# A change to a kernel

A Trainium2 kernel in raw Bass. Each change is traced through the code before it is run; then its result is given, and at the end why.

## The inputs

From the reference program:

~~~python
D_MODEL = 1024
BATCH = 1
SEQ = 512
DEPTH = 2
GRID_W = 64
CTX_LEN = 256
N_MIXERS = 2
NORM_EPS = 1e-6
MLA_HEADS = 8
QK_NOPE = 128
QK_ROPE = 64
V_DIM = 128
Q_LORA = 256
KV_LORA = 128
MLA_WIDTH = MLA_HEADS * V_DIM
MLA_IN_WIDTH = Q_LORA + KV_LORA + QK_ROPE + MLA_WIDTH
ROPE_AXIS_DIM = QK_ROPE // 2
ROPE_THETA = 10000.0
Q_BLOCK = 128
FOURIER_WIDTH = D_MODEL
FOURIER_GROUPS = 8
FOURIER_GROUP_DIM = FOURIER_WIDTH // FOURIER_GROUPS
N_MLA_LAYERS = (DEPTH + 1) // 2
N_FOURIER_LAYERS = DEPTH // 2
ADA_STD = 0.5 * D_MODEL ** -0.5
DEPTH_2 = 1
MOBA_HEADS = 8
MOBA_HEAD_DIM = 64
MOBA_BLOCK = 256
MOBA_TOPK = 3
MOBA_Q_CHUNK = 32
GLA_HEADS = 4
GLA_DK = D_MODEL // 2 // GLA_HEADS
GLA_DV = D_MODEL // GLA_HEADS
GLA_GATE_RANK = 16
GLA_GATE_TAU = 16.0
GLA_CHUNK = 64
T5_BUCKETS = 32
T5_MAX_DIST = 128
D_FF = 4 * D_MODEL
EPS = 1e-6
MOBA_WIDTH = MOBA_HEADS * MOBA_HEAD_DIM
GLA_K_WIDTH = GLA_HEADS * GLA_DK
GLA_V_WIDTH = GLA_HEADS * GLA_DV
D_IN = sum(IN_SPLIT_SIZES)
def setup_inputs(seed=0):
    out = dict(first_inputs(seed))
    for name, value in second_inputs(seed + 1).items():
        if name != "x":
            out[name + "_2"] = value
    return out
def setup_inputs(seed=0):
    import zlib
    import numpy as np
    out = dict(_drawn_inputs(seed))
    spreads = {}
    factors = {'ctx': 7.263,
     'norm_g': 8.0,
     'b_ada': 3.451,
     'mla_g_qa': 8.0,
     'mla_g_kva': 8.0,
     'moba_q_norm_g_2': 8.0,
     'moba_k_norm_g_2': 8.0,
     'gla_gate_bias_2': 4.037,
     'gla_out_norm_g_2': 3.493,
     't5_bias_2': 3.232}
    for name, (base, spread) in spreads.items():
        noise = np.random.default_rng([zlib.crc32(name.encode()), seed]).standard_normal(out[name].shape)
        drawn = base * np.exp(spread * noise) if base else spread * noise
        out[name] = jnp.asarray(drawn.astype(out[name].dtype))
    for name, factor in factors.items():
        out[name] = (out[name] * factor).astype(out[name].dtype)
    return out
~~~

## The kernel

This version passes the check below. Parts that the changes do not touch are left out, as marked.

~~~python
import math
from contextlib import ExitStack
import numpy as np
import concourse.bass as bass
from concourse import mybir
P = 128
T = 512
TC = 256
TK = T + TC
D = 1024
KC = D // P
TT = T // P
EPS = 1e-6
NEG = -1e30
HEADS = 8
# ... lines 16 to 23 left out
MH = 8
MD = 64
BUCKETS = 32
MAX_DIST = 128
TOEP = T + P
GH = 4
DK = 128
DV = 256
RANK = 16
# ... lines 33 to 40 stand in the diff
for _n, _r in VECS:
    ROW[_n] = sum(r for _, r in VECS[:len(ROW)])
NROWS = sum(r for _, r in VECS)
def shape_constants():
    out = {}
    out["identity"] = np.eye(P, dtype=np.float32)
    pick = np.zeros((P, 224), np.float32)
# ... lines 48 to 85 left out
        self.sem, self.base, self.k = sem, 0, 0
# ... lines 87 to 95 left out
def build(nc, d):
# ... lines 97 to 101 left out
    with ctx:
        KB = 1024
        BASE = 16512
        def at(name, kb, shape, dt=f32):
            return nc.alloc_sbuf_tensor_at(name, shape, dt, offset=BASE + int(kb * KB))
        def sem(name):
            return ctx.enter_context(nc.semaphore(name))
        HT = at("residual", 0, [P, KC, T])
        UH = at("u_hi", 16, [P, KC, T], f32r)
        UL = at("u_lo", 32, [P, KC, T], f32r)
        RAW = at("w_raw", 48, [P, 2, KC * P])
        WH = at("w_hi", 56, [P, 4, KC * P], f32r)
        WL = at("w_lo", 72, [P, 4, KC * P], f32r)
        YH = at("y_hi", 88, [P, KC, T], f32r)
        YL = at("y_lo", 104, [P, KC, T], f32r)
        SG = at("gated", 120, [P, KC, T])
# ... lines 118 to 120 left out
        ONES = at("ones", 153, [P, P])
        COLS = at("cols", 153.5, [P, P])
        ADAL = [at(f"ada_lat{n}", 154 + 0.125 * n, [P, 24]) for n in range(2)]
        ADAC = at("ada_ctx", 154.25, [P, 16])
        MULL = [at(f"mul_lat{n}", 154.375 + 0.0625 * n, [P, KC]) for n in range(2)]
        MULC = at("mul_ctx", 154.5, [P, KC])
        CACT = at("c_act", 154.5625, [P, KC, 2])
        RSC = at("row_rstd", 154.6875, [P, 8])
        NMAX = at("neg_max", 154.75, [P, 4])
        PSUM_ = at("prob_sum", 154.8125, [P, 4])
        EPST = at("eps", 154.875, [P, 1])
# ... lines 132 to 136 left out
        SQ = at("squares", 160, [P, 2, T])
        E = at("stage", 164, [P, 2, T])
# ... lines 139 to 186 left out
        LWR = at("low_raw", 176, [P, KC, P])
        LWH, LWL = at("low_hi", 180, [P, KC, P], f32r), at("low_lo", 184, [P, KC, P], f32r)
        GLO = at("g_low", 188, [RANK, T])
        GUP = at("gate_up", 190, [RANK, T])
        MN = at("log_decay", 192, [P, GH, T])
        RST = at("chunk_starts", 202, [P, T])
        BT = at("decay_sum", 96, [P, GH, T])
        GQK = at("gqk", 168, [P, 4, T])
        SALL = at("states", 176, [P, NCH - 1, DV])
        SH, SL = at("states_hi", 183, [P, NCH - 1, DV], f32r), at("states_lo", 190, [P, NCH - 1, DV], f32r)
        KDH, KDL = at("kdec_hi", 197, [P, TT, DK], f32r), at("kdec_lo", 199, [P, TT, DK], f32r)
        AMH, AML = at("attn_hi", 201, [P, T], f32r), at("attn_lo", 203, [P, T], f32r)
# ... lines 199 to 205 stand in the diff
            return PB[:, b * T + o:b * T + o + n]
        def kv_bank(c):
            return bank(4 + 2 * (c % 2) + c // 4, DV, (c // 2) % 2 * DV)
        def f(ap):
            return ap.bitcast(f32)
        raw_full = [sem(f"raw_full{s}") for s in range(2)]
        hi_done = sem("w_hi_done")
        lo_done = sem("w_lo_done")
        tile_done = sem("tile_done")
# ... lines 215 to 249 left out
        o_mm, o_e, o_hi, o_lo = sem("pv_mm"), sem("o_gated"), sem("o_hi"), sem("o_lo")
# ... lines 251 to 267 left out
        M0 = TT * HEADS
        gm_s, bm_e = sem("gate_moba"), sem("branch_moba")
        s_low = sem("low_loaded")
        l_hi, l_lo, l_mm, l_cp, l_up = sem("low_hi_done"), sem("low_lo_done"), sem("low_mm"), sem("low_copied"), sem("gate_up_mm")
        l_abs, l_min, l_ln, b_done = sem("gate_abs"), sem("gate_min"), sem("gate_log"), sem("decay_done")
        g_raw, gv_hi, gv_lo = sem("gqk_copied"), sem("gv_hi_done"), sem("gv_lo_done")
        g_ex, g_e, g_hi, g_lo = sem("exp_done"), sem("qk_decayed"), sem("qk_hi_done"), sem("qk_lo_done")
        kd_d, kd_x, kd_e, kd_t = sem("kdec_exponent"), sem("kdec_exp"), sem("kdec_done"), sem("kdec_turned")
        kd_hi, kd_lo = sem("kdec_hi_done"), sem("kdec_lo_done")
# ... lines 277 to 283 stand in the diff
        toep = nc.dram_tensor("bias_scratch", (MH, P, TOEP), f32)
        OUT = at("out_rows", 16, [P, TT, D])
        block = ctx.enter_context(nc.Block())
        def raw_count(t0, i, j, per=4):
            return 16 * (t0 // 2 + j // 2 + 1) + (0 if i is None else 8 * per * i)
        def tile_no(t0, i, j, per=4):
            return t0 + j if i is None else per * i + (t0 + j)
# ... lines 291 to 300 left out
        def _(sp):
# ... lines 302 to 318 left out
            def load_tile(t0, i, j, src, k, per=4):
                if t0 or j >= 2:
                    sp.wait_ge(lo_done, tile_no(t0 - 1, i, j, per))
                sp.dma_start(RAW[:, j % 2, :].rearrange("p (k n) -> p k n", k=k), src.rearrange("(k p) n -> p k n", p=P))\
                    .then_inc(raw_full[j % 2], 16)
            def load(t0, n, w, c0):
                if n == 1:
                    for j in range(4):
                        load_tile(t0, None, j, w[:, c0 + j * P:c0 + (j + 1) * P], KC)
                else:
                    with sp.Fori(0, n) as i:
                        for j in range(4):
                            load_tile(t0, i, j, w[:, bass.ds(4 * P * i + (c0 + j * P), P)], KC)
# ... lines 332 to 346 left out
            for r in range(8):
                if r >= 2:
                    sp.wait_ge(ada_used, r - 1)
                if r == 3:
                    gate_tile(2)
                    gate_tile(3)
                    sp.wait_ge(tile_done, 4)
# ... lines 354 to 356 left out
            def head_weights(i):
                for j in range(4):
                    sp.wait_ge(lo_done, tile_no(HD - 1, i, j))
# ... lines 360 to 369 left out
            sp.wait_ge(o_lo, HEADS)
# ... lines 371 to 377 left out
            mw, kw, vw = MH * MD, GH * DK, GH * DV
            sp.wait_ge(f_lo, KC)
            sp.wait_ge(bias_out, 16)
            sp.dma_start(BIAS[:], bass.AP(toep, P - 1, [[TOEP - 1, P], [P * TOEP, MH], [1, T]])).then_inc(s_bias, 16)
            load(MV, 1, w, 2 * mw)
            with sp.Fori(0, 2) as i:
                for j in range(4):
                    load_tile(MQ, i, j, w[:, bass.ds(2 * P * i + (mw * (j // 2) + P * (j % 2)), P)], KC, 8)
                for j in range(4):
                    load_tile(MQ + 4, i, j, w[:, bass.ds(4 * P * i + (3 * mw + 2 * kw + vw + RANK + vw + P * j), P)], KC, 8)
            for j in range(4):
                load_tile(BM, None, j, d["w_branch_moba_2"][:, 2 * P * j:2 * P * (j + 1)], 4)
            sp.wait_ge(o_lo, HEADS + MH)
            sp.dma_start(CMASK[:], d["chunk_causal"]).then_inc(s_mask, 16)
            low = 3 * mw + 2 * kw + vw
            sp.dma_start(LWR[:], w[:, low:low + P].rearrange("(k p) n -> p k n", p=P)).then_inc(s_low, 16)
# ... lines 394 to 403 stand in the diff
            def quarter(i):
                for b in range(8):
                    c = slice(D * 3 + P * b, D * 3 + P * (b + 1)) if i is None else bass.ds(D * i + P * b, P)
                    load_tile(FF + 48 * (i is None) + (b // 4) * 4, i, b % 4, d["w_up_2"][:, c], KC, 16)
                for b in range(8):
                    r = slice(D * 3, D * 4) if i is None else bass.ds(D * i, D)
                    load_tile(FF + 48 * (i is None) + 8 + (b // 4) * 4, i, b % 4, d["w_down_2"][r, P * b:P * (b + 1)], KC, 16)
# ... lines 411 to 417 left out
            sp.wait_ge(out_s, 16 * TT)
        @block.gpsimd
        def _(pool):
            def split_lo(t0, i, j, per=4):
                pool.wait_ge(hi_done, tile_no(t0 + 1, i, j, per))
                pool.tensor_tensor(WL[:, j, :], RAW[:, j % 2, :], f(WH[:, j, :]), ALU.subtract).then_inc(lo_done, 1)
# ... lines 424 to 427 left out
            def add_square(n, c, slot):
                pool.wait_ge(norm["sq"], so_far(n, "sq") + c + 1)
                pool.wait_ge(norm["acc"], so_far(n, "acc") + c + 2)
                pool.tensor_tensor(ACC[:], ACC[:], SQ[:, slot, :], ALU.add).then_inc(norm["acc"], 1)
# ... lines 432 to 470 left out
            with pool.Fori(0, 2) as i:
                for j in range(4):
                    split_lo(MQ + 4, i, j, 8)
                pool.wait_ge(q_lo, 4 * i + 4)
                for n in range(2):
                    for dst, src in ((VSH, VH), (VSL, VL)):
                        pool.tensor_copy(dst[:, n, :, :], f(src[:, :, bass.ds(2 * P * i + n * P, P)])).then_inc(vs_done, 1)
                for j in range(4):
                    split_lo(MQ + 8, i, j, 8)
            for j in range(4):
# ... lines 481 to 494 stand in the diff
                    split_lo(BG + 4, i, j)
            pool.wait_ge(norm["rstd"], so_far(2, "rstd") + 1)
            clear_sum(3)
            with pool.Fori(0, 2) as i:
                for j in range(4):
                    c = 4 * i + j
                    add_square(3, c, j % 2)
                    pool.wait_ge(norm["h"], so_far(3, "h") + c + 1)
                    split_lo(WO + 4, i, j)
            def quarter(i):
                t0 = FF + 48 * (i is None)
# ... lines 506 to 514 left out
        def _(act):
            def split_hi(t0, i, j, per=4):
                act.wait_ge(raw_full[j % 2], raw_count(t0, i, j, per))
                act.activation(WH[:, j, :], RAW[:, j % 2, :], ACT.Copy).then_inc(hi_done, 1)
            act.wait_ge(cols_done, 1)
            for n in range(2):
                act.activation(CACT[:, :, n], COLS[:, 8 * n:8 * n + 8], ACT.Silu).then_inc(cact_done, 1)
# ... lines 522 to 527 left out
            for m in range(TC // P):
                act.wait_ge(row_ss, TT + m)
                act.activation(JUNK[:], CTOK[:, m, :], ACT.Square, accum_out=RSC[:, TT + m:TT + m + 1]).then_inc(row_ss, 1)
            act.wait_ge(row_ss, 6)
            act.wait_ge(ones_set, 3)
            act.activation(RSC[:, 0:6], RSC[:, 0:6], ACT.Sqrt, scale=1.0 / D, bias=EPST[:]).then_inc(row_ss, 1)
# ... lines 534 to 541 left out
            for n in range(2 * KC):
                c, lat = n % KC, n < KC
                act.wait_ge(u0_e, n + 1)
                act.activation(UH[:, c, :] if lat else UCH[:, c, :], E[:, n % 2, 0:T if lat else TC], ACT.Copy).then_inc(u0_hi, 1)
# ... lines 546 to 577 left out
            with act.Fori(0, 2) as i:
# ... lines 579 to 597 left out
                def exps(j, q):
                    n = 16 * i + (4 * j + q)
                    act.wait_ge(s_max, n + 1)
                    act.activation(PA[:, q % 2, :], PB[:, (4 + 2 * (q % 2)) * T:(4 + 2 * (q % 2)) * T + TK], ACT.Exp, scale=MLA_SCALE,
                                   bias=NMAX[:, q % 2:q % 2 + 1], accum_out=PSUM_[:, q % 2:q % 2 + 1]).then_inc(s_exp, 1)
# ... lines 603 to 715 left out
            with act.Fori(0, 2) as i:
                def gate(j, b):
                    act.wait_ge(tile_done, tile_no(MQ + 5, i, j, 8))
                    act.activation(MX[:, 4 * i + j, :], bank(b), ACT.Copy).then_inc(gm_s, 1)
                    split_hi(MQ + 8, i, j, 8)
                act.wait_ge(o_lo, 4 * i + HEADS)
                for j in range(4):
                    act.wait_ge(tile_done, tile_no(MQ + 1, i, j, 8))
                    if j >= 2:
                        act.wait_ge(q_ss, 4 * i + (j - 1))
                    act.activation(SQ[:, j % 2, :], bank(j), ACT.Square).then_inc(q_sq, 1)
                    split_hi(MQ + 4, i, j, 8)
                act.wait_ge(q_ss, 4 * i + 4)
                act.activation(RROW[:], bank(4), ACT.Sqrt, scale=1.0 / MD, bias=EPST[:]).then_inc(q_rt, 1)
                gate(0, 6)
                for j in range(4):
                    act.wait_ge(q_e, 4 * i + (j + 1))
                    act.activation(QKH[:, j, :], E[:, j % 2, :], ACT.Copy).then_inc(q_hi, 1)
# ... lines 734 to 743 left out
                def output(m):
                    rows = slice(MD * (m % 2), MD * (m % 2 + 1))
                    act.wait_ge(o_mm, 4 * i + (HEADS + m + 1))
                    act.activation(YH[rows, 2 * i + m // 2, :], bank(m % 2)[rows, :], ACT.Copy).then_inc(o_hi, 1)
# ... lines 748 to 758 left out
                    turned(m, 2)
                    if m < 3:
                        exps(m + 1, 1)
                    turned(m, 3)
                    if m % 2 == 0:
                        gate(2 + m // 2, 2 + m // 2)
                output(3)
            for c in range(KC):
                act.activation(MX[:, c, :], MX[:, c, :], ACT.Sigmoid).then_inc(gm_s, 1)
            for j in range(4):
                act.wait_ge(tile_done, BM + j + 1)
                split_hi(GK, None, j)
            act.wait_ge(s_low, 32)
            act.activation(LWH[:], LWR[:], ACT.Copy).then_inc(l_hi, 1)
            act.wait_ge(l_mm, 1)
            act.activation(GLO[:], bank(4)[0:RANK, :], ACT.Copy).then_inc(l_cp, 1)
            gb = ROW["gate_bias"]
            for h in range(GH):
                act.wait_ge(l_min, h + 1)
                act.activation(BT[:, h, :], bank(h), ACT.Abs, bias=COLS[:, gb + h:gb + h + 1]).then_inc(l_abs, 1)
            act.wait_ge(l_abs, GH)
# ... lines 780 to 829 stand in the diff
                    c = 4 * i + j
                    act.wait_ge(tile_done, tile_no(BG + 1, i, j))
                    split_hi(BG + 4, i, j)
                    act.wait_ge(x_e, c + 1)
                    act.activation(UH[:, c, :], E[:, j % 2, :], ACT.Copy).then_inc(x_hi, 1)
            square_steps(3, WO)
            root(3, 4)
            u_hi(3)
            def quarter(i):
                t0 = FF + 48 * (i is None)
                at8 = lambda k: 24 + k if i is None else 8 * i + k
                for b in range(8):
                    j = b % 4
                    act.wait_ge(tile_done, tile_no(t0 + (b // 4) * 4 + 1, i, j, 16))
                    if b >= 2:
                        act.wait_ge(f_ylo, at8(b - 1))
                    act.activation(E[:, b % 2, :], bank(j), ACT.Relu).then_inc(f_r, 1)
                    split_hi(t0 + (b // 4) * 4 + 4, i, j, 16)
                    act.wait_ge(f_r, at8(b + 1))
                    act.activation(YH[:, b, :], E[:, b % 2, :], ACT.Square).then_inc(f_sq, 1)
                act.wait_ge(f_ylo, at8(8))
                for b in range(8 if i is not None else 4):
                    j = b % 4
                    act.wait_ge(tile_done, tile_no(t0 + 8 + (b // 4) * 4 + 1, i, j, 16))
# ... lines 854 to 861 left out
        def _(v):
            steps = Steps(link_s)
            def link(ins):
                ins.then_inc(link_s, 1)
                steps.k += 1
                v.wait_ge(link_s, steps.now())
            v.memset(ONES[:], 1.0).then_inc(ones_set, 1)
            v.memset(EPST[:], EPS).then_inc(ones_set, 1)
            v.memset(RSC[:], 0.0).then_inc(ones_set, 1)
            v.wait_ge(cols_t, 1)
            v.tensor_copy(COLS[:, 0:NROWS], bank(7, NROWS)).then_inc(cols_done, 1)
# ... lines 873 to 877 left out
            for m in range(TT):
                v.tensor_scalar(XTOK[:, m, :], XTOK[:, m, :], RSC[:, m:m + 1], None, ALU.mult).then_inc(x_scaled, 1)
            for m in range(TC // P):
                v.tensor_scalar(CTOK[:, m, :], CTOK[:, m, :], RSC[:, TT + m:TT + m + 1], None, ALU.mult).then_inc(x_scaled, 1)
# ... lines 882 to 892 left out
            for n in range(2 * KC + 1):
                if n < 2 * KC:
                    c, lat = n % KC, n < KC
                    mul, add = (MULL[0], ADAL[0]) if lat else (MULC, ADAC)
# ... lines 897 to 914 left out
            def modulation(r):
# ... lines 916 to 920 left out
                for k in range(1, KC):
                    ins = v.scalar_tensor_tensor(acc, w[:, k, :], CACT[:, k, 0:1], acc, ALU.mult, ALU.add)
# ... lines 923 to 948 left out
            with v.Fori(0, 2) as i:
# ... lines 950 to 965 left out
                def scale(j, q):
# ... lines 967 to 1113 left out
            with v.Fori(0, 2) as i:
# ... lines 1115 to 1117 left out
                def normed(j):
                    v.wait_ge(q_sp, 4 * i + (j + 1))
                    if j >= 2:
                        v.wait_ge(q_lo, 4 * i + (j - 1))
                    v.tensor_scalar(E[:, j % 2, :], bank(j), QGAIN[:] if j < 2 else COLS[:, ROW["k_norm"]:ROW["k_norm"] + 1], None, ALU.mult)\
                        .then_inc(q_g, 1)
                    v.wait_ge(q_g, 4 * i + (j + 1))
                    v.tensor_tensor(E[:, j % 2, :], bank(5 - j % 2), E[:, j % 2, :], ALU.mult).then_inc(q_e, 1)
                def low(j):
                    v.wait_ge(q_hi, 4 * i + (j + 1))
                    v.tensor_tensor(QKL[:, j, :], E[:, j % 2, :], f(QKH[:, j, :]), ALU.subtract).then_inc(q_lo, 1)
# ... lines 1129 to 1141 left out
                def scale(m, q):
# ... lines 1143 to 1145 left out
                    v.tensor_scalar(MP[:, x, 0:w], MP[:, x, 0:w], NMAX[:, x:x + 1], None, ALU.mult).then_inc(s_scaled, 1)
                def turned(m, q):
                    v.wait_ge(t_hi, 16 * i + (M0 + 4 * m + q + 1))
                    s = slice(q * P, (q + 1) * P)
                    v.tensor_tensor(MTL[:, 0:q + 1, s], bank(6 + q % 2, (q + 1) * P).rearrange("p (k n) -> p k n", n=P),
                                    f(MTH[:, 0:q + 1, s]), ALU.subtract).then_inc(t_lo, 1)
                def output(m):
                    rows = slice(MD * (m % 2), MD * (m % 2 + 1))
                    v.wait_ge(o_hi, 4 * i + (HEADS + m + 1))
                    v.tensor_tensor(YL[rows, 2 * i + m // 2, :], bank(m % 2)[rows, :], f(YH[rows, 2 * i + m // 2, :]), ALU.subtract)\
                        .then_inc(o_lo, 1)
# ... lines 1157 to 1159 left out
                for m in range(4):
# ... lines 1161 to 1169 left out
                        top(m + 1, 0)
                    scale(m, 3)
                    turned(m, 2)
                    if m < 3:
                        top(m + 1, 1)
                        scale(m + 1, 0)
                    turned(m, 3)
                output(3)
            steps.leave(2)
            for j in range(4):
                v.wait_ge(tile_done, BM + j + 1)
                v.wait_ge(gm_s, KC + 2 * j + 2)
                v.tensor_tensor(MX[:, 2 * j, :], MX[:, 2 * j, :], bank(j), ALU.mult)
                v.tensor_tensor(MX[:, 2 * j + 1, :], MX[:, 2 * j + 1, :], bank(4 + j), ALU.mult).then_inc(bm_e, 1)
            v.wait_ge(l_hi, 1)
            v.tensor_tensor(LWL[:], LWR[:], f(LWH[:]), ALU.subtract).then_inc(l_lo, 1)
            link(v.memset(RST[:], 1.0))
            link(v.memset(RST[:].rearrange("p (n c) -> p n c", c=CH)[:, :, 0:1], 0.0))
            v.memset(AMF[:], 0.0).then_inc(on_done, 1)
            gb = ROW["gate_bias"]
            for h in range(GH):
                v.wait_ge(l_up, h + 1)
                v.tensor_scalar(MN[:, h, :], bank(h), COLS[:, gb + h:gb + h + 1], 0.0, ALU.add, ALU.min).then_inc(l_min, 1)
            v.wait_ge(l_ln, 1)
            v.wait_ge(l_min, GH)
            link(v.tensor_tensor(MN[:], MN[:], BT[:], ALU.subtract))
            for h in range(GH):
                v.tensor_tensor_scan(BT[:, h, :], RST[:], MN[:, h, :], 0.0, ALU.mult, ALU.add).then_inc(b_done, 1)
# ... lines 1198 to 1222 stand in the diff
                                      CMASK[:].unsqueeze(1).to_broadcast([P, TT, P]),
                                      bank(0).rearrange("p (k n) -> p k n", n=P)).then_inc(am_f, 1)
                    v.wait_ge(am_hi, n + 1)
# ... lines 1226 to 1262 stand in the diff
            steps.leave(2)
            with v.Fori(0, 2) as i:
                for j in range(4):
                    c = 4 * i + j
                    v.wait_ge(tile_done, tile_no(WO + 1, i, j))
                    v.tensor_tensor(HT[:, c, :], bank(j), HT[:, c, :], ALU.add).then_inc(norm["h"], 1)
            u_split(3, ROW["norm2"])
            def quarter(i):
                t0 = FF + 48 * (i is None)
                at8 = lambda k: 24 + k if i is None else 8 * i + k
                for b in range(8):
# ... lines 1274 to 1276 left out
                    v.tensor_tensor(YL[:, b, :], SQ[:, b % 2, :], f(YH[:, b, :]), ALU.subtract).then_inc(f_ylo, 1)
                for b in range(8):
                    v.wait_ge(tile_done, tile_no(t0 + 8 + (b // 4) * 4 + 1, i, b % 4, 16))
                    v.tensor_tensor(HT[:, b, :], bank(b % 4), HT[:, b, :], ALU.add).then_inc(f_h, 1)
# ... lines 1281 to 1286 left out
        def _(pe):
            def three(out, ah, al, bh, bl, first, last):
                pe.matmul(out, ah, bh, start=first, stop=False)
                pe.matmul(out, ah, bl, start=False, stop=False)
                return pe.matmul(out, al, bh, start=False, stop=last)
            def wsl(w, j, k):
                return w[:, j, k * P:(k + 1) * P]
            def product(t, j, xh, xl, n=KC, ready=None, before=0):
                pe.wait_ge(lo_done, t + 1)
                for k in range(n):
                    if ready is not None:
                        pe.wait_ge(ready, before + (k + 1))
                    mm = three(bank(j), wsl(WH, j, k), wsl(WL, j, k), xh[:, k, :], xl[:, k, :], k == 0, k == n - 1)
                mm.then_inc(tile_done, 1)
            def linear(t0, xh, xl, ready=None, before=0):
                with pe.Fori(0, 2) as i:
                    for j in range(4):
                        product(tile_no(t0, i, j), j, xh, xl, ready=ready if j == 0 else None, before=before)
# ... lines 1305 to 1309 left out
            pe.matmul(PB[0:MH, 5 * T:5 * T + P], T5[:], HOT[:, T:TOEP], start=True, stop=True).then_inc(bias_mm, 1)
# ... lines 1311 to 1505 left out
            def rows_product(t0, m, b, ready=None, before=0):
                s = slice(m * P, (m + 1) * P)
                out = bank(b).rearrange("p (a n) -> p a n", n=P)
                for k in range(KC):
                    if ready is not None:
                        pe.wait_ge(ready, before + k + 1)
                    mm = three(out, UH[:, k, s], UL[:, k, s], WH[:, :, k * P:(k + 1) * P], WL[:, :, k * P:(k + 1) * P],
                               k == 0, k == KC - 1)
                mm.then_inc(tile_done, 1)
# ... lines 1515 to 1517 left out
            with pe.Fori(0, 2) as i:
# ... lines 1519 to 1570 left out
                for m in range(4):
# ... lines 1572 to 1577 left out
                    if m < 3:
                        scores(m + 1, 0)
                    turn(m, 2)
                    if m < 3:
                        scores(m + 1, 1)
                    turn(m, 3)
# ... lines 1584 to 1630 stand in the diff
                        rows = slice(CH * (c % 2), CH * (c % 2 + 1))
                        vals = slice(hh * DV, (hh + 1) * DV)
# ... lines 1633 to 1660 stand in the diff
            def quarter(i):
                t0 = FF + 48 * (i is None)
                for b in range(8):
                    product(tile_no(t0 + (b // 4) * 4, i, b % 4, 16), b % 4, UH, UL, ready=norm["lo"] if b == 0 else None, before=so_far(3, "lo"))
                for b in range(8):
                    product(tile_no(t0 + 8 + (b // 4) * 4, i, b % 4, 16), b % 4, YH, YL, ready=f_ylo if b == 0 else None,
# ... lines 1667 to 1707 left out
~~~

## The check

Each version is built for the chip and then run in the instruction-level simulator with its race detector on. The run must end, and the outputs must be finite and agree with the reference within bounds. A version can fail by a data race, a semaphore race, a deadlock, NaN or inf, wrong values, a read of memory that it has not written, or a refusal by the build. The simulator fills memory that was never written with NaN and refuses most reads of bytes that still belong to an earlier tile. The race detector takes semaphore waits and drains, with what follows from them, as order. Queue order serves between TensorE's matmuls and transposes, except in the row-tile case below; on another engine it does not order a compute instruction's write after an earlier compute instruction's read, whatever the distance. It also counts as data races, when nothing orders them, two engines on one PSUM bank and 32-partition quadrant, reads included; two matmuls from different row tiles of one tiling mode into one bank and quadrant; and two Pool instructions in which different Q7 cores both read or both write the same 16 partitions, the cores being counted from each operand's start partition. A wait on an engine's compute instruction covers its earlier compute instructions. Most reads of SBUF or PSUM bytes last written under another tensor's name are refused, padding included.

## Change 1, to the kernel above

~~~diff
--- before.py
+++ after.py
@@ -33,8 +33,8 @@
 TAU = 16.0
 CH = 64
 NCH = T // CH
-A0, G1, HD, MO, FG, FZ, FO, MV, MQ, BM, GK, GO, GG, BG, WO, FF = (
-    0, 4, 12, 20, 28, 36, 44, 52, 56, 72, 76, 92, 100, 108, 116, 124)
+A0, G1, HD, MO, FG, FZ, FO, MV, MQ, BM, GK, GG, BG, WO, FF = (
+    0, 4, 12, 20, 28, 36, 44, 52, 56, 72, 76, 100, 108, 116, 124)
 VECS = [("c", 8), ("c_ctx", 8), ("norm_g", 16), ("b_ada", 48), ("final_g", 8), ("norm1", 8), ("norm2", 8),
         ("g_qa", 2), ("g_kva", 1), ("gate_bias", 4), ("out_norm", 2), ("q_norm", 1), ("k_norm", 1)]
 ROW = {}
@@ -199,7 +199,10 @@
         AMF = at("attn", 205, [P, T])
         EB, EN = at("exp_decay", 156, [P, T]), at("exp_growth", 158, [P, T])
         GVH, GVL = at("gv_hi", 88, [P, TT, T], f32r), at("gv_lo", 104, [P, TT, T], f32r)
-        QDH, QDL = at("qdec_hi", 112, [P, T], f32r), at("qdec_lo", 114, [P, T], f32r)
+        QDH = [at("qdec_hi0", 112, [P, T], f32r), at("qdec_hi1", 168, [P, T], f32r)]
+        QDL = [at("qdec_lo0", 114, [P, T], f32r), at("qdec_lo1", 172, [P, T], f32r)]
+        DEC = at("chunk_decay", 154.6875, [P, 2, NCH])
+        GSIG = at("gate_gla_sb", 168, [P, KC, T])
         KIH, KIL = at("kinv_hi", 116, [P, T], f32r), at("kinv_lo", 118, [P, T], f32r)
         PB = ctx.enter_context(nc.psum_tensor("psum", [P, 8 * T], f32))
         def bank(b, n=T, o=0):
@@ -277,7 +280,7 @@
         at_mm, am_f, am_hi, am_lo = sem("attn_mm"), sem("attn_masked"), sem("attn_hi_done"), sem("attn_lo_done")
         kv_mm, st_f, st_hi, st_lo = sem("kv_mm"), sem("states_done"), sem("states_hi_done"), sem("states_lo_done")
         go_mm, go_sq, go_ss, go_rt, on_done = sem("gla_o_mm"), sem("gla_o_sq"), sem("gla_o_sums"), sem("gla_o_sqrt"), sem("gla_o_normed")
-        y_s, y_e, y_hi, y_lo = sem("g_out_silu"), sem("g_out_gated"), sem("gy_hi_done"), sem("gy_lo_done")
+        g_si, y_s, y_e, y_hi, y_lo = sem("g_out_silu"), sem("g_out_copied"), sem("g_out_gated"), sem("gy_hi_done"), sem("gy_lo_done")
         gg_s = sem("gate_gla")
         x_e, x_hi, x_lo = sem("mixed_e"), sem("mixed_hi"), sem("mixed_lo")
         f_r, f_sq, f_ylo, f_h = sem("relu_done"), sem("relu_sq_hi"), sem("relu_sq_lo"), sem("ff_added")
@@ -394,10 +397,11 @@
             sp.dma_start(GUP[:], d["gla_gate_up_2"]).then_inc(s_low, 16)
             with sp.Fori(0, 2) as i:
                 for j in range(4):
-                    load_tile(GK, i, j, w[:, bass.ds(2 * P * i + (3 * mw + kw * (j // 2) + P * (j % 2)), P)], KC, 8)
-                for j in range(4):
-                    load_tile(GK + 4, i, j, w[:, bass.ds(2 * DV * i + (3 * mw + 2 * kw + P * j), P)], KC, 8)
-            load(GO, 2, w, low + RANK)
+                    load_tile(GK, i, j, w[:, bass.ds(2 * P * i + (3 * mw + kw * (j // 2) + P * (j % 2)), P)], KC, 12)
+                for j in range(4):
+                    load_tile(GK + 4, i, j, w[:, bass.ds(2 * DV * i + (3 * mw + 2 * kw + P * j), P)], KC, 12)
+                for j in range(4):
+                    load_tile(GK + 8, i, j, w[:, bass.ds(2 * DV * i + (low + RANK + P * j), P)], KC, 12)
             load(GG, 2, w, low + RANK + vw + D)
             load(BG, 2, d["w_branch_gla_2"], 0)
             load(WO, 2, d["w_out_2"], 0)
@@ -481,14 +485,12 @@
                 pool.wait_ge(bm_e, j + 1)
                 split_lo(GK, None, j)
             with pool.Fori(0, 2) as i:
-                for j in range(4):
-                    split_lo(GK + 4, i, j, 8)
-                for j in range(4):
-                    split_lo(GK + 8, i, j, 8)
-            for t0 in (GO, GG):
-                with pool.Fori(0, 2) as i:
+                for t0 in (GK + 4, GK + 8, GK + 12):
                     for j in range(4):
-                        split_lo(t0 + 4, i, j)
+                        split_lo(t0, i, j, 12)
+            with pool.Fori(0, 2) as i:
+                for j in range(4):
+                    split_lo(GG + 4, i, j)
             with pool.Fori(0, 2) as i:
                 for j in range(4):
                     pool.wait_ge(x_e, 4 * i + (j + 1))
@@ -780,50 +782,78 @@
             act.activation(BT[:], BT[:], ACT.Exp, scale=-1.0).then_inc(l_abs, 1)
             act.wait_ge(l_abs, GH + 1)
             act.activation(BT[:], BT[:], ACT.Ln, bias=1.0).then_inc(l_ln, 1)
-            act.wait_ge(b_done, GH)
             with act.Fori(0, 2) as i:
                 for j in range(4):
-                    act.wait_ge(tile_done, tile_no(GK + 1, i, j, 8))
+                    act.wait_ge(tile_done, tile_no(GK + 1, i, j, 12))
                     act.activation(GQK[:, j, :], bank(j), ACT.Copy).then_inc(g_raw, 1)
-                    split_hi(GK + 4, i, j, 8)
-                for m in range(TT):
-                    act.wait_ge(tile_done, tile_no(GK + 5, i, m, 8))
-                    act.activation(GVH[:, m, :], bank(4 + m), ACT.Copy).then_inc(gv_hi, 1)
-                for j in range(4):
-                    split_hi(GK + 8, i, j, 8)
-                for hh in range(2):
+                    split_hi(GK + 4, i, j, 12)
+                def decays(hh):
                     n = 2 * i + hh
                     act.activation(EB[:], BT[:, n, :], ACT.Exp, scale=1.0 / TAU).then_inc(g_ex, 1)
                     act.activation(EN[:], BT[:, n, :], ACT.Exp, scale=-1.0 / TAU).then_inc(g_ex, 1)
+                    act.activation(DEC[:, hh, :].unsqueeze(2), BT[:, n, :].rearrange("p (n c) -> p n c", c=CH)[:, :, CH - 1:CH],
+                                   ACT.Exp, scale=1.0 / TAU).then_inc(g_ex, 1)
+                def operands(hh):
+                    n = 2 * i + hh
                     act.wait_ge(g_e, 4 * i + (2 * hh + 1))
-                    act.activation(QDH[:], E[:, 0, :], ACT.Copy).then_inc(g_hi, 1)
+                    act.activation(QDH[hh][:], E[:, 0, :], ACT.Copy).then_inc(g_hi, 1)
                     act.wait_ge(g_e, 4 * i + (2 * hh + 2))
+                    if hh:
+                        act.wait_ge(at_mm, n)
                     act.activation(KIH[:], E[:, 1, :], ACT.Copy).then_inc(g_hi, 1)
                     act.wait_ge(kd_d, n + 1)
                     act.activation(SQ[:, 0, :], SQ[:, 0, :], ACT.Exp, scale=1.0 / TAU).then_inc(kd_x, 1)
+                def attention(hh):
+                    n = 2 * i + hh
                     act.wait_ge(am_f, n + 1)
                     act.activation(AMH[:], AMF[:], ACT.Copy).then_inc(am_hi, 1)
                     act.wait_ge(kd_t, n + 1)
                     act.activation(KDH[:], bank(1).rearrange("p (k n) -> p k n", n=P), ACT.Copy).then_inc(kd_hi, 1)
-                    act.wait_ge(st_f, n + 1)
+                def states(hh):
+                    act.wait_ge(st_f, 2 * i + (hh + 1))
                     act.activation(SH[:], SALL[:], ACT.Copy).then_inc(st_hi, 1)
+                def squares(hh):
                     for x in range(2):
                         act.wait_ge(go_mm, 4 * i + (2 * hh + x + 1))
                         act.activation(SQ[:, x, :], bank(2 + x), ACT.Square).then_inc(go_sq, 1)
+                def out_gate(j, b):
+                    act.wait_ge(tile_done, tile_no(GK + 9, i, j, 12))
+                    act.activation(SG[:, 4 * i + j, :], bank(b), ACT.Copy).then_inc(y_s, 1)
+                    split_hi(GK + 12, i, j, 12)
+                def root_silu(hh):
+                    n = 2 * i + hh
                     act.wait_ge(go_ss, n + 1)
-                    act.activation(E[:, 0, :], bank(0), ACT.Sqrt, scale=1.0 / DV, bias=EPST[:]).then_inc(go_rt, 1)
+                    act.activation(E[:, 0, :], bank(4 if hh else 1), ACT.Sqrt, scale=1.0 / DV, bias=EPST[:]).then_inc(go_rt, 1)
+                    act.activation(SG[:, bass.ds(4 * i + 2 * hh, 2), :], SG[:, bass.ds(4 * i + 2 * hh, 2), :], ACT.Silu).then_inc(g_si, 1)
+                act.wait_ge(b_done, GH)
+                decays(0)
+                operands(0)
+                for m in range(TT):
+                    act.wait_ge(tile_done, tile_no(GK + 5, i, m, 12))
+                    act.activation(GVH[:, m, :], bank(4 + m), ACT.Copy).then_inc(gv_hi, 1)
+                for j in range(4):
+                    split_hi(GK + 8, i, j, 12)
+                attention(0)
+                decays(1)
+                operands(1)
+                out_gate(0, 2)
+                states(0)
+                out_gate(1, 0)
+                attention(1)
+                squares(0)
+                out_gate(2, 0)
+                root_silu(0)
+                states(1)
+                out_gate(3, 0)
+                squares(1)
+                root_silu(1)
+            for c in range(KC):
+                act.wait_ge(y_e, c + 1)
+                act.activation(YH[:, c, :], SG[:, c, :], ACT.Copy).then_inc(y_hi, 1)
             with act.Fori(0, 2) as i:
                 for j in range(4):
-                    c = 4 * i + j
-                    act.wait_ge(tile_done, tile_no(GO + 1, i, j))
-                    act.activation(E[:, j % 2, :], bank(j), ACT.Silu).then_inc(y_s, 1)
-                    split_hi(GO + 4, i, j)
-                    act.wait_ge(y_e, c + 1)
-                    act.activation(YH[:, c, :], SQ[:, j % 2, :], ACT.Copy).then_inc(y_hi, 1)
-            with act.Fori(0, 2) as i:
-                for j in range(4):
                     act.wait_ge(tile_done, tile_no(GG + 1, i, j))
-                    act.activation(SG[:, 4 * i + j, :], bank(j), ACT.Sigmoid).then_inc(gg_s, 1)
+                    act.activation(GSIG[:, 4 * i + j, :], bank(j), ACT.Sigmoid).then_inc(gg_s, 1)
                     split_hi(GG + 4, i, j)
             with act.Fori(0, 2) as i:
                 for j in range(4):
@@ -1198,25 +1228,23 @@
             v.wait_ge(s_mask, 16)
             with v.Fori(0, 2) as i:
                 steps.loop(i, 2 * 7)
-                for m in range(TT):
-                    v.wait_ge(gv_hi, 4 * i + (m + 1))
-                    v.tensor_tensor(GVL[:, m, :], bank(4 + m), f(GVH[:, m, :]), ALU.subtract).then_inc(gv_lo, 1)
-                for hh in range(2):
+                def operands(hh):
                     n = 2 * i + hh
-                    v.wait_ge(g_raw, 4 * i + 4)
-                    v.wait_ge(g_ex, 4 * i + (2 * hh + 1))
+                    v.wait_ge(g_ex, 6 * i + (3 * hh + 1))
                     v.scalar_tensor_tensor(E[:, 0, :], GQK[:, hh, :], DK ** -0.5, EB[:], ALU.mult, ALU.mult).then_inc(g_e, 1)
-                    v.wait_ge(g_ex, 4 * i + (2 * hh + 2))
+                    v.wait_ge(g_ex, 6 * i + (3 * hh + 2))
                     v.tensor_tensor(E[:, 1, :], GQK[:, 2 + hh, :], EN[:], ALU.mult).then_inc(g_e, 1)
                     b3 = BT[:, n, :].rearrange("p (n c) -> p n c", c=CH)
                     v.tensor_tensor(SQ[:, 0, :].rearrange("p (n c) -> p n c", c=CH), b3[:, :, CH - 1:CH].to_broadcast([P, NCH, CH]), b3,
                                     ALU.subtract).then_inc(kd_d, 1)
                     v.wait_ge(g_hi, 4 * i + (2 * hh + 1))
-                    v.tensor_tensor(QDL[:], E[:, 0, :], f(QDH[:]), ALU.subtract).then_inc(g_lo, 1)
+                    v.tensor_tensor(QDL[hh][:], E[:, 0, :], f(QDH[hh][:]), ALU.subtract).then_inc(g_lo, 1)
                     v.wait_ge(g_hi, 4 * i + (2 * hh + 2))
                     v.tensor_tensor(KIL[:], E[:, 1, :], f(KIH[:]), ALU.subtract).then_inc(g_lo, 1)
                     v.wait_ge(kd_x, n + 1)
                     v.tensor_tensor(SQ[:, 1, :], GQK[:, 2 + hh, :], SQ[:, 0, :], ALU.mult).then_inc(kd_e, 1)
+                def attention(hh):
+                    n = 2 * i + hh
                     v.wait_ge(at_mm, n + 1)
                     v.tensor_copy(DUMMY[:, 0:1], EPST[:])
                     v.copy_predicated(AMF[:].rearrange("p (k n) -> p k n", n=P),
@@ -1226,37 +1254,56 @@
                     v.tensor_tensor(AML[:], AMF[:], f(AMH[:]), ALU.subtract).then_inc(am_lo, 1)
                     v.wait_ge(kd_hi, n + 1)
                     v.tensor_tensor(KDL[:], bank(1).rearrange("p (k n) -> p k n", n=P), f(KDH[:]), ALU.subtract).then_inc(kd_lo, 1)
+                def states(hh):
+                    n = 2 * i + hh
                     v.wait_ge(kv_mm, n + 1)
                     ins = v.tensor_copy(SALL[:, 0, :], kv_bank(0))
                     for c in range(1, NCH - 1):
                         link(ins)
-                        ins = v.scalar_tensor_tensor(SALL[:, c, :], SALL[:, c - 1, :], EB[:, CH * c + CH - 1:CH * c + CH],
-                                                     kv_bank(c), ALU.mult, ALU.add)
+                        ins = v.scalar_tensor_tensor(SALL[:, c, :], SALL[:, c - 1, :], DEC[:, hh, c:c + 1], kv_bank(c), ALU.mult, ALU.add)
                     ins.then_inc(st_f, 1)
-                    v.wait_ge(st_hi, n + 1)
+                def states_lo(hh):
+                    v.wait_ge(st_hi, 2 * i + (hh + 1))
                     v.tensor_tensor(SL[:], SALL[:], f(SH[:]), ALU.subtract).then_inc(st_lo, 1)
+                def normed(hh):
+                    n = 2 * i + hh
                     v.wait_ge(go_rt, n + 1)
                     link(v.reciprocal(E[:, 0, :], E[:, 0, :]))
                     og = ROW["out_norm"]
-                    v.scalar_tensor_tensor(SG[:, 4 * i + 2 * hh, :], bank(2), COLS[:, og:og + 1], E[:, 0, :], ALU.mult, ALU.mult)
-                    v.scalar_tensor_tensor(SG[:, 4 * i + 2 * hh + 1, :], bank(3), COLS[:, og + 1:og + 2], E[:, 0, :], ALU.mult, ALU.mult)\
-                        .then_inc(on_done, 1)
-                    v.wait_ge(on_done, n + 2)
+                    tmp = (E[:, 1, :], EN[:])
+                    for x in range(2):
+                        v.scalar_tensor_tensor(tmp[x], bank(2 + x), COLS[:, og + x:og + x + 1], E[:, 0, :], ALU.mult, ALU.mult).then_inc(on_done, 1)
+                    v.wait_ge(on_done, 4 * i + (2 * hh + 3))
+                    v.wait_ge(g_si, n + 1)
+                    for x in range(2):
+                        c = 4 * i + 2 * hh + x
+                        v.tensor_tensor(SG[:, c, :], SG[:, c, :], tmp[x], ALU.mult).then_inc(y_e, 1)
+                v.wait_ge(g_raw, 4 * i + 4)
+                operands(0)
+                for m in range(TT):
+                    v.wait_ge(gv_hi, 4 * i + (m + 1))
+                    v.tensor_tensor(GVL[:, m, :], bank(4 + m), f(GVH[:, m, :]), ALU.subtract).then_inc(gv_lo, 1)
+                attention(0)
+                operands(1)
+                states(0)
+                states_lo(0)
+                attention(1)
+                states(1)
+                normed(0)
+                states_lo(1)
+                normed(1)
+                v.wait_ge(y_e, 4 * i + 4)
             steps.leave(2)
-            with v.Fori(0, 2) as i:
-                for j in range(4):
-                    c = 4 * i + j
-                    v.wait_ge(y_s, c + 1)
-                    v.tensor_tensor(SQ[:, j % 2, :], E[:, j % 2, :], SG[:, c, :], ALU.mult).then_inc(y_e, 1)
-                    v.wait_ge(y_hi, c + 1)
-                    v.tensor_tensor(YL[:, c, :], SQ[:, j % 2, :], f(YH[:, c, :]), ALU.subtract).then_inc(y_lo, 1)
+            for c in range(KC):
+                v.wait_ge(y_hi, c + 1)
+                v.tensor_tensor(YL[:, c, :], SG[:, c, :], f(YH[:, c, :]), ALU.subtract).then_inc(y_lo, 1)
             with v.Fori(0, 2) as i:
                 steps.loop(i, 4)
                 for j in range(4):
                     c = 4 * i + j
                     v.wait_ge(tile_done, tile_no(BG + 1, i, j))
                     v.wait_ge(gg_s, c + 1)
-                    link(v.tensor_tensor(E[:, j % 2, :], bank(j), SG[:, c, :], ALU.mult))
+                    link(v.tensor_tensor(E[:, j % 2, :], bank(j), GSIG[:, c, :], ALU.mult))
                     v.tensor_tensor(E[:, j % 2, :], E[:, j % 2, :], MX[:, c, :], ALU.add).then_inc(x_e, 1)
                     v.wait_ge(x_hi, c + 1)
                     v.tensor_tensor(UL[:, c, :], E[:, j % 2, :], f(UH[:, c, :]), ALU.subtract).then_inc(x_lo, 1)
@@ -1584,47 +1631,45 @@
                     if m % 2 == 0:
                         gate(2 + m // 2, 2 + m // 2)
                 output(3)
-            for j in range(4):
+            def branch(j):
                 pe.wait_ge(lo_done, BM + j + 1)
-                if j == 0:
-                    pe.wait_ge(o_lo, HEADS + MH)
                 for o in range(2):
                     for k in range(4):
                         s = slice(2 * P * k + P * o, 2 * P * k + P * (o + 1))
                         mm = three(bank(4 * o + j), WH[:, j, s], WL[:, j, s], YH[:, k, :], YL[:, k, :], k == 0, k == 3)
                 mm.then_inc(tile_done, 1)
+            pe.wait_ge(o_lo, HEADS + MH)
+            branch(0)
+            branch(1)
             pe.wait_ge(l_lo, 1)
-            pe.wait_ge(bm_e, 4)
             for k in range(KC):
-                mm = three(bank(4), LWH[:, k, :], LWL[:, k, :], UH[:, k, :], UL[:, k, :], k == 0, k == KC - 1)
+                mm = three(bank(7), LWH[:, k, :], LWL[:, k, :], UH[:, k, :], UL[:, k, :], k == 0, k == KC - 1)
             mm.then_inc(l_mm, 1)
+            branch(2)
             pe.wait_ge(s_low, 32)
             pe.wait_ge(l_cp, 1)
+            branch(3)
             for h in range(GH):
+                pe.wait_ge(bm_e, h + 1)
                 pe.matmul(bank(h), GUP[:, h * DK:(h + 1) * DK], GLO[:], start=True, stop=True).then_inc(l_up, 1)
-            pe.wait_ge(l_min, GH)
-            pe.wait_ge(l_ln, 1)
+            pe.wait_ge(l_abs, GH)
             with pe.Fori(0, 2) as i:
-                pe.wait_ge(on_done, 2 * i + 1)
-                for j in range(4):
-                    product(tile_no(GK, i, j, 8), j, UH, UL)
-                pe.wait_ge(lo_done, tile_no(GK + 8, i, 0, 8))
-                for m in range(TT):
-                    rows_product(GK + 4, m, 4 + m)
-                for hh in range(2):
+                def attention(hh):
                     n = 2 * i + hh
-                    pe.wait_ge(g_lo, 4 * i + (2 * hh + 2))
-                    if hh == 1:
-                        pe.wait_ge(go_rt, n)
-                    for k in range(TT):
-                        s = slice(k * P, (k + 1) * P)
-                        mm = three(bank(0, P, k * P), KIH[:, s], KIL[:, s], QDH[:, s], QDL[:, s], True, True)
-                    mm.then_inc(at_mm, 1)
+                    if hh == 0:
+                        pe.wait_ge(g_lo, 4 * i + 2)
                     pe.wait_ge(kd_e, n + 1)
                     for k in range(TT):
                         mm = pe.transpose(bank(1, P, k * P), SQ[:, 1, k * P:(k + 1) * P], IDENT[:])
                     mm.then_inc(kd_t, 1)
-                    pe.wait_ge(kd_lo, n + 1)
+                    if hh:
+                        pe.wait_ge(y_s, 4 * i + 2)
+                    for k in range(TT):
+                        s = slice(k * P, (k + 1) * P)
+                        mm = three(bank(0, P, k * P), KIH[:, s], KIL[:, s], QDH[hh][:, s], QDL[hh][:, s], True, True)
+                    mm.then_inc(at_mm, 1)
+                def kv(hh):
+                    pe.wait_ge(kd_lo, 2 * i + (hh + 1))
                     if hh == 0:
                         pe.wait_ge(gv_lo, 4 * i + 4)
                     for c in range(NCH - 1):
@@ -1633,28 +1678,64 @@
                         mm = three(kv_bank(c), KDH[rows, c // 2, :], KDL[rows, c // 2, :],
                                    GVH[rows, c // 2, vals], GVL[rows, c // 2, vals], True, True)
                     mm.then_inc(kv_mm, 1)
+                def inside(hh):
+                    n = 2 * i + hh
                     pe.wait_ge(am_lo, n + 1)
-                    if hh == 1:
-                        pe.wait_ge(on_done, n + 1)
+                    if hh:
+                        pe.wait_ge(on_done, 4 * i + 3)
+                    else:
+                        pe.wait_ge(y_s, 4 * i + 1)
                     for x in range(2):
                         for k in range(TT):
                             vals = slice(hh * DV + x * P, hh * DV + (x + 1) * P)
                             s = slice(k * P, (k + 1) * P)
                             three(bank(2 + x, P, k * P), GVH[:, k, vals], GVL[:, k, vals], AMH[:, s], AML[:, s], k == 0, False)
-                    pe.wait_ge(st_lo, n + 1)
+                def across(hh):
+                    pe.wait_ge(st_lo, 2 * i + (hh + 1))
                     for x in range(2):
                         for c in range(1, NCH):
                             s, vals = slice(c * CH, (c + 1) * CH), slice(x * P, (x + 1) * P)
-                            mm = three(bank(2 + x, CH, c * CH), SH[:, c - 1, vals], SL[:, c - 1, vals], QDH[:, s], QDL[:, s],
+                            mm = three(bank(2 + x, CH, c * CH), SH[:, c - 1, vals], SL[:, c - 1, vals], QDH[hh][:, s], QDL[hh][:, s],
                                        False, c == NCH - 1)
                         mm.then_inc(go_mm, 1)
+                def sums_out(hh):
                     for x in range(2):
                         pe.wait_ge(go_sq, 4 * i + (2 * hh + x + 1))
-                        mm = pe.matmul(bank(0), ONES[:], SQ[:, x, :], start=x == 0, stop=x == 1)
+                        mm = pe.matmul(bank(4 if hh else 1), ONES[:], SQ[:, x, :], start=x == 0, stop=x == 1)
                     mm.then_inc(go_ss, 1)
-            pe.wait_ge(on_done, GH + 1)
-            linear(GO, UH, UL)
-            linear(GG, UH, UL)
+                def out_gate(j, b):
+                    pe.wait_ge(lo_done, tile_no(GK + 9, i, j, 12))
+                    if j == 3:
+                        pe.wait_ge(y_s, 4 * i + 3)
+                    for k in range(KC):
+                        mm = three(bank(b), wsl(WH, j, k), wsl(WL, j, k), UH[:, k, :], UL[:, k, :], k == 0, k == KC - 1)
+                    mm.then_inc(tile_done, 1)
+                for j in range(4):
+                    if j == 2:
+                        pe.wait_ge(on_done, 4 * i + 1)
+                    product(tile_no(GK, i, j, 12), j, UH, UL)
+                pe.wait_ge(lo_done, tile_no(GK + 8, i, 0, 12))
+                for m in range(TT):
+                    rows_product(GK + 4, m, 4 + m)
+                attention(0)
+                out_gate(0, 2)
+                kv(0)
+                inside(0)
+                out_gate(1, 0)
+                attention(1)
+                across(0)
+                kv(1)
+                out_gate(2, 0)
+                sums_out(0)
+                out_gate(3, 0)
+                inside(1)
+                across(1)
+                sums_out(1)
+            with pe.Fori(0, 2) as i:
+                for j in range(4):
+                    if j == 2:
+                        pe.wait_ge(on_done, 2 * GH + 1)
+                    product(tile_no(GG, i, j), j, UH, UL)
             linear(BG, YH, YL, ready=y_lo)
             linear(WO, UH, UL, ready=x_lo)
             sums(3, 4)
~~~

### Trace

1. Hunks in the diff's order.
   - Constants: `GO` goes; `GK` stays 76, `GG` stays 100.
   - Buffers: `QDH`/`QDL` become pairs, with second slots at 168 and 172 over `GQK`. New `DEC` at 154.6875 and `GSIG` at 168.
   - Semaphores: `g_si` is added, `y_s` renamed.
   - SP: the GK loop loads 12 tiles per trip, using `RAW`, `raw_full`, `lo_done`.
   - Pool: `split_lo` over `GK + 4`, `+ 8`, `+ 12` with per=12.
   - Act: loop split into `decays`, `operands`, `attention`, `states`, `squares`, `out_gate`, `root_silu`.
   - Vector: the same split, with `normed` using `E[:, 1, :]` and `EN` as temporaries.
   - PE: `branch(j)` is defined, and the low-rank product moves between `branch(1)` and `branch(2)` and from bank 4 to bank 7. The loop is then reordered with `out_gate` in banks 2 and 0.

2. Tile numbers. GK has 24 tiles, 76 to 99. `tile_no(GK + 12, 0, j, 12)` = 88 + j, the first tiles of trip 1. For i=1 it is 100 + j, which is `GG`. SP, Pool and Act use the same numbers, so this closes.

3. `QDH[1]` covers 168 to 170 (`GQK[:, 0]`) and `QDL[1]` covers 172 to 174 (`GQK[:, 2]`). Are those still read when overwritten? Head 0's last reads are the `g_e` and `kd_e` operations in Vector's `operands(0)`. Act writes `QDH[1]` after `g_e` ≥ 4i+3, which covers them. Vector writes `QDL[1]` after `g_hi` ≥ 4i+3, which follows that same wait. Head 1 reads rows 1 and 3 only. Trip 1's rewrite of `GQK` follows `tile_done` from PE products queued after `across(1)`. Closed.

4. `DEC` is 2 × 8 × 4 = 64 bytes, from 154.6875 to 154.75, just short of `NMAX`. It is written by Act as the third `g_ex`. Vector's `states` read follows a `g_hi` that Act posts after it. Closed.

5. PE banks within the loop. `attention(1)` takes bank 0 after `y_s` ≥ 4i+2, and `out_gate(3, 0)` after `y_s` ≥ 4i+3. `inside(0)` takes bank 2 after `y_s` ≥ 4i+1, and `inside(1)` after `on_done` ≥ 4i+3. `kv(1)` follows `st_lo`, so the bank 4 to 7 reads are done. `sums_out(1)` in bank 4 follows `across(1)`'s `st_lo` wait. Closed.

6. The PE section before the loop, new order:
   `pe.wait_ge(o_lo, HEADS + MH)`, `branch(0)`, `branch(1)`, `pe.wait_ge(l_lo, 1)`, low product with `l_mm`, `branch(2)`, `pe.wait_ge(l_cp, 1)`, `branch(3)`.
   Each branch gives one `tile_done`: after `branch(0)` it is 73, after `branch(1)` 74. PE then waits for `l_lo` ≥ 1. Who posts `l_lo`?

7. `l_lo` is posted by Vector:
   `v.wait_ge(l_hi, 1)`, then `v.tensor_tensor(LWL[:], LWR[:], f(LWH[:]), ALU.subtract).then_inc(l_lo, 1)`.
   These stand after the loop `for j in range(4): v.wait_ge(tile_done, BM + j + 1)`. That loop is printed and lies in no hunk. With BM = 72 its trips wait for 73, 74, 75 and 76. Trips 0 and 1 can proceed; trip 2 needs 75, which is `branch(2)`.

8. `l_hi` is posted by Act: `act.activation(LWH[:], LWR[:], ACT.Copy).then_inc(l_hi, 1)`. It too follows `for j in range(4): act.wait_ge(tile_done, BM + j + 1)` with `split_hi(GK, None, j)`. These lines lie before Act's hunk, which begins at the `Exp` of `BT`, so they are unchanged. Act also stops at j=2, waiting for 75.

9. Could something else raise `tile_done` to 75? On PE nothing is queued between `branch(1)` and the wait. The overview of the Trainium skill says each engine has its own instruction stream and synchronizes only through semaphores, so PE does not run `branch(2)` past a wait it has not met. Could `l_lo` have another poster? Printed code has one, and its name serves this product alone. The circle is:
   - PE waits for `l_lo`.
   - Vector and Act wait for `tile_done` 75.
   - `tile_done` 75 waits on PE.
   In the old order all four branches ran before `pe.wait_ge(l_lo, 1)`, so Act and Vector got past their loops first. The cycle is new, and it holds on every schedule.

10. The reader of the moved product. PE now writes bank 7, but Act's unchanged line is `act.activation(GLO[:], bank(4)[0:RANK, :], ACT.Copy)`. Bank 4 would hold `branch(0)`'s second half (`bank(4 * o + j)`, o=1, j=0), so `GLO` would be wrong. This point lies behind the stop in step 9 and is never reached.

11. `EN` across trips. In trip 0, `normed(1)` has Vector read `EN` in the last `y_e` operation. In trip 1, Act's `decays(0)` writes `EN`. Act's path from Vector is `on_done` ≥ 5 through PE's j=2 product and `tile_done`. The `y_e` read comes after `on_done` 5 on Vector. `v.wait_ge(y_e, 4 * i + 4)` holds only Vector, and `b_done` ≥ GH is old. In the printed lines nothing orders this pair, so it is a second fault, also behind the stop.

12. `GSIG` spans 168 to 184, over `GQK`, `SALL` and part of `SH`. Its writes follow `tile_done` from GG products queued after `across(1)`, whose `st_lo` wait covers the `SALL` reads. `GSIG` is read only after `gg_s`. Closed.

13. Ranking. The circle of steps 6 to 9 is met first, before the GLA loop starts, and is certain. The stale bank 4 read and the `EN` pair come later in program order. The forecast is that the run stops with PE at `l_lo`, and Act and Vector at the third branch tile: a deadlock.

Verdict before the run: it deadlocks (chance of passing: 2 in 100).

### Result

The version deadlocked.

~~~text
DeadlockException: Deadlock detected!
simulate(): machine quiescent with 40 timeline(s) still parked — deadlock:
  core 0 I-10301: parked on SemWait { wait: SyncWait { sync_type: semaphore, id: 103, ant_name: Some("w_lo_done"), wait_mode: sem_ge_reg, wait_value: None, wait_reg: Some("SP_tmp_658") }, receive_overhead_ns: 0 }
  core 0 I-1375: parked on SemWait { wait: SyncWait { sync_type: semaphore, id: 200, ant_name: Some("branch_moba"), wait_mode: sem_ge_imm, wait_value: Some(3), wait_reg: None }, receive_overhead_ns: 8 }
  core 0 I-2807: parked on SemWait { wait: SyncWait { sync_type: semaphore, id: 104, ant_name: Some("tile_done"), wait_mode: sem_ge_imm, wait_value: Some(75), wait_reg: None }, receive_overhead_ns: 4 }
  core 0 I-5093: parked on SemWait { wait: SyncWait { sync_type: semaphore, id: 104, ant_name: Some("tile_done"), wait_mode: sem_ge_imm, wait_value: Some(75), wait_reg: None }, receive_overhead_ns: 11 }
  core 0 I-8290: parked on SemWait { wait: SyncWait { sync_type: semaphore, id: 203, ant_name: Some("low_lo_done"), wait_mode: sem_ge_imm, wait_value: Some(1), wait_reg: None }, receive_overhead_ns: 29 }
[cut]
~~~

## Trying a fix

Steps 6 to 9 found it: I-8290 is PE at low_lo_done 1, I-2807 and I-5093 wait for tile_done 75. Moving only l_hi and l_lo would form a second circle: branch(3) waits for l_cp, and Act's copy for tile_done 76. The copy moves too. Steps 10 and 11 are mended.

~~~diff
--- before.py
+++ after.py
@@ -768,11 +768,12 @@
             for c in range(KC):
                 act.activation(MX[:, c, :], MX[:, c, :], ACT.Sigmoid).then_inc(gm_s, 1)
+            act.wait_ge(s_low, 32)
+            act.activation(LWH[:], LWR[:], ACT.Copy).then_inc(l_hi, 1)
             for j in range(4):
                 act.wait_ge(tile_done, BM + j + 1)
                 split_hi(GK, None, j)
-            act.wait_ge(s_low, 32)
-            act.activation(LWH[:], LWR[:], ACT.Copy).then_inc(l_hi, 1)
-            act.wait_ge(l_mm, 1)
-            act.activation(GLO[:], bank(4)[0:RANK, :], ACT.Copy).then_inc(l_cp, 1)
+                if j == 1:
+                    act.wait_ge(l_mm, 1)
+                    act.activation(GLO[:], bank(7)[0:RANK, :], ACT.Copy).then_inc(l_cp, 1)
             gb = ROW["gate_bias"]
             for h in range(GH):
@@ -827,4 +828,5 @@
                     act.activation(SG[:, bass.ds(4 * i + 2 * hh, 2), :], SG[:, bass.ds(4 * i + 2 * hh, 2), :], ACT.Silu).then_inc(g_si, 1)
                 act.wait_ge(b_done, GH)
+                act.wait_ge(y_e, 4 * i)
                 decays(0)
                 operands(0)
@@ -1207,4 +1209,6 @@
                 output(3)
             steps.leave(2)
+            v.wait_ge(l_hi, 1)
+            v.tensor_tensor(LWL[:], LWR[:], f(LWH[:]), ALU.subtract).then_inc(l_lo, 1)
             for j in range(4):
                 v.wait_ge(tile_done, BM + j + 1)
@@ -1212,6 +1216,4 @@
                 v.tensor_tensor(MX[:, 2 * j, :], MX[:, 2 * j, :], bank(j), ALU.mult)
                 v.tensor_tensor(MX[:, 2 * j + 1, :], MX[:, 2 * j + 1, :], bank(4 + j), ALU.mult).then_inc(bm_e, 1)
-            v.wait_ge(l_hi, 1)
-            v.tensor_tensor(LWL[:], LWR[:], f(LWH[:]), ALU.subtract).then_inc(l_lo, 1)
             link(v.memset(RST[:], 1.0))
             link(v.memset(RST[:].rearrange("p (n c) -> p n c", c=CH)[:, :, 0:1], 0.0))
~~~

Both low-rank splits now precede the branch loops; SP's load follows o_lo, which likely covers the earlier users of 176 to 190. Act copies bank 7 after its second branch wait, so l_cp can release branch(3). Waiting for y_e at 4 * i puts the EN reads before the next trip's write. The main risk is a fault in the reordered GLA loop that the deadlock hid, or an unseen user of the low buffers. Chance of passing: 80 in 100.

The patched version passed the check.

The run confirms that the patch cures the circle and that the whole passes the simulator's check; the patched version was not run on a chip. The `bank(7)` read and the `y_e` wait were not run alone, so neither is proven singly. The reordered products stay. Given up is any overlap of `decays(0)` with the previous trip's last `y_e` operations. The `GLO` copy could also stand before Act's branch loop.

## Why change 1 failed

The rule comes from the code, with the Trainium skill's overview: engines have separate instruction streams and meet only through semaphores, so a wait must not stand ahead of work that its own poster needs first. Before the change, PE queued all four branches ahead of its wait for the low-rank operand, and that order protected the unchanged loops on Act and Vector. A chip would hang too.

The trace in hindsight. Steps 6 to 9 decided it. The first result confirms that cycle and nothing behind it.

Step 10's stale `bank(4)` read was real in the failing text, and the patched version reads `bank(7)`. Step 11's `EN` pair was not reached in the failing run; the patched version orders it with `act.wait_ge(y_e, 4 * i)`, and no run had the pair without that wait. The closures of steps 3, 5 and 12 on buffers and banks were not reached in the failing run; the patched version ran those lines and the check reported nothing there.

To carry over. When a product is moved earlier among others on one engine, trace each semaphore it waits for back to its poster, and check that the poster does not stand behind a wait for a product now queued after it.
